# A change to a kernel

A Trainium2 kernel in raw Bass. Each change is traced through the code before it is run; then its result is given, and at the end why.

## The inputs

From the reference program:

~~~python
D_MODEL = 1024
BATCH = 1
SEQ = 128
DEPTH = 1
DEC_BATCH = 1
DEC_SEQ = 512
PAST_LEN = 128
GRID_W = 64
D_MIX = D_MODEL
N_HEADS_A = 8
HEAD_DIM_A = 64
D_ATT = N_HEADS_A * HEAD_DIM_A
WIN_R = 8
WIN_C = 16
Q_BLOCK = 128
D_RNN = D_MODEL // 4
RG_BLOCKS = 4
RG_BLK = D_RNN // RG_BLOCKS
RG_CONV = 4
RG_C = 8.0
D_HY = D_MODEL // 4
HY_ORDER = 2
HY_CONV = 3
POS_EMB_DIM = 33
FILTER_HIDDEN = 64
N_GROUPS = 4
EXPERTS_PER_GROUP = 4
N_EXPERTS = N_GROUPS * EXPERTS_PER_GROUP
D_EXPERT = 256
TOP_K = 2
D_IN = 3 * D_ATT + 2 * D_RNN + 3 * D_HY
ALPHA = (2.0 * DEPTH) ** 0.25
OUT_SCALE = (8.0 * DEPTH) ** -0.25
LN_EPS = 1e-5
F32 = jnp.float32
kernel_name = 'hybrid_natten_rglru_hyena_hmoe_step'
~~~

The reference program's inputs, by name, type and shape:

~~~text
x_prompt: float32 [1, 128, 1024]
x_sample: float32 [1, 512, 1024]
cache_k: float32 [1, 1, 128, 8, 64]
cache_v: float32 [1, 1, 128, 8, 64]
state_rglru: float32 [1, 1, 2, 256]
c: float32 [1, 1024]
c_ctx: float32 [1024]
w_mod: float32 [1, 1024, 6144]
b_mod: float32 [1, 6144]
w_in: float32 [1, 1024, 2816]
attn_rpb: float32 [1, 8, 15, 31]
rg_conv_w: float32 [1, 4, 256]
rg_conv_b: float32 [1, 256]
rg_wa: float32 [1, 2, 4, 64, 64]
rg_ba: float32 [1, 2, 256]
rg_wx: float32 [1, 2, 4, 64, 64]
rg_bx: float32 [1, 2, 256]
rg_lambda: float32 [1, 2, 256]
hy_conv_w: float32 [1, 3, 768]
hy_conv_b: float32 [1, 768]
hy_w1: float32 [1, 33, 64]
hy_b1: float32 [1, 64]
hy_w2: float32 [1, 64, 64]
hy_b2: float32 [1, 64]
hy_w3: float32 [1, 64, 1024]
hy_freq: float32 [1, 2, 64]
hy_decay: float32 [1, 4, 256]
hy_skip: float32 [1, 2, 256]
w_out: float32 [1, 1024, 1024]
ln1_g: float32 [1, 1024]
ln1_b: float32 [1, 1024]
router_wg: float32 [1, 1024, 4]
router_bg: float32 [1, 4]
router_we: float32 [1, 1024, 16]
router_be: float32 [1, 16]
moe_w_gate: float32 [1, 16, 1024, 256]
moe_w_up: float32 [1, 16, 1024, 256]
moe_w_down: float32 [1, 16, 256, 1024]
ln2_g: float32 [1, 1024]
ln2_b: float32 [1, 1024]
~~~

## The kernel

This version passes the check below. Parts that the changes do not touch are left out, as marked.

~~~python
import math
from contextlib import ExitStack
import numpy as np
import concourse.bass as bass
from concourse import mybir
P = 128
D = 1024
KT = D // P
NCTX, NLAT = 128, 512
NTOK = NCTX + NLAT
TT = NTOK // P
H, HD = 8, 64
GRID, ROWS = 64, 8
WIN_R, WIN_C = 8, 16
NHY = 256
NE, NG, EPG, FE = 16, 4, 4, 256
MIN_TILES = 2 * NTOK // P
MAX_TILES = 26
ALPHA = 2.0 ** 0.25
LN_EPS = 1e-5
HIDDEN = 64
FEATS = 33
WPC = 256
RING = 3
NMOD1 = 16
NMOD2 = 32
BIG = 1e30
DCPAD = 63
HALF = NTOK // 2
HROWS = (HALF - NCTX) // GRID
LATW = [256, 384, 384, 256]
KEY0 = [0, 0, 1, 2]
COLOFF = [0, -16, -16, -16]
_COLS = {}
def _layout():
    at = 0
    for name, n in (("b_mod", NMOD1), ("rg_cw", 8), ("rg_cb", 2), ("ba", 4), ("bx", 4), ("lam", 4), ("h0", 4),
                    ("hy_cw", 18), ("hy_cb", 6), ("hy_b1", 1), ("hy_b2", 1), ("freq", 2),
                    ("negt", 5), ("not0", 1), ("dc_lat", 1), ("ds_lat", 1), ("dc_ctx", 1), ("ds_ctx", 1),
                    ("iota4", 4), ("iota26", 26), ("even13", 13)):
        _COLS[name] = (at, n)
        at += n
    return at
NPAR = _layout()
def build(nc, t):
    F = mybir.dt.float32
    I32 = mybir.dt.int32
    ALU = mybir.AluOpType
    ACT = mybir.ActivationFunctionType
    AX = mybir.AxisListType
    V, S, G, T = nc.vector, nc.scalar, nc.gpsimd, nc.tensor
    ctx = ExitStack()
    with ctx:
        def sem(name):
            return ctx.enter_context(nc.semaphore(name))
        ARENA = 52900
        def split_view(name, at, *dims):
            with nc.sbuf_tensor(name + "_before", [P, at], F), \
                    nc.sbuf_tensor(name, [P, dims[0] * dims[1]], mybir.dt.float32r) as a:
                return a[:, :].rearrange("p (a b) -> p a b", a=dims[0])
        SM = 1504
        MTAT = SM + RING * KT * WPC
        UTLAT = MTAT + KT * NTOK + TT * D + 11264 + 4 * NTOK
        UTH = [split_view(f"u_high{k}", MTAT + k * NTOK, 1, NTOK)[:, 0, :] for k in range(KT)]
        UTL = [split_view(f"u_low{k}", UTLAT + k * NTOK, 1, NTOK)[:, 0, :] for k in range(KT)]
        WL = [split_view(f"w_low{q}", SM + q * KT * WPC, KT, WPC) for q in range(2)]
        WH = [split_view(f"w_high{q}", SM + 2 * KT * WPC + q * KT * P, KT, P) for q in range(2)]
        arena = ctx.enter_context(nc.sbuf_tensor("arena", [P, ARENA], F))
        eids = ctx.enter_context(nc.sbuf_tensor("expert_of_tile", [P, MAX_TILES], I32))
        npair = ctx.enter_context(nc.sbuf_tensor("tile_pairs", [P, 1], I32))
        slots = ctx.enter_context(nc.sbuf_tensor("slots", [P, 2 * TT], I32))
        tokid = ctx.enter_context(nc.sbuf_tensor("token_ids", [P, TT], I32))
        zeroid = ctx.enter_context(nc.sbuf_tensor("zero_ids", [P, MAX_TILES], I32))
        toks = ctx.enter_context(nc.sbuf_tensor("token_of_slot", [P, MAX_TILES], I32))
        tokc = ctx.enter_context(nc.sbuf_tensor("token_of_slot_now", [P, 2], I32))
        B = [ctx.enter_context(nc.psum_tensor(f"bank{i}", [P, 512], F)) for i in range(8)]
        class Region:
            def __init__(self, start, size):
                self.at, self.end = start, start + size
            def take(self, *dims):
                n = 1
                for d in dims:
                    n *= d
                a = arena[:, self.at:self.at + n]
                self.at += n
                assert self.at <= self.end, (self.at, self.end)
                if len(dims) == 2:
                    a = a.rearrange("p (a b) -> p a b", a=dims[0])
                elif len(dims) == 3:
                    a = a.rearrange("p (a b c) -> p a b c", a=dims[0], b=dims[1])
                return a
        base = Region(0, 1700)
        ident = base.take(P)
        upper = base.take(P)
        ones = base.take(P)
        params = base.take(NPAR)
        cond = base.take(KT, 2)
# ... lines 98 to 100 left out
        modc = base.take(2 * NMOD1)
# ... lines 102 to 115 left out
        MT = Region(MTAT, KT * NTOK).take(KT, NTOK)
        LATE = MTAT + KT * NTOK
        xr_ = Region(LATE, TT * D)
        X = xr_.take(TT, D)
        xr2 = Region(LATE, TT * D)
        HYT = xr2.take(TT, 3 * NHY)
        GATE = xr2.take(2, NTOK)
        h1 = Region(xr_.end, 11264)
        HC = h1.take(4, 512)
        HS = h1.take(4, 512)
        HDm = h1.take(512)
        HCc = h1.take(512)
        HSc = h1.take(512)
        HDc = h1.take(512)
        RT = h1.take(4, 2, NTOK)
        RTC = RT.rearrange("p a b c -> p (a b c)")
        UTF = RTC.rearrange("p (k n) -> p k n", k=KT)
        mrow1 = RTC[0:2, 0:P * NMOD1]
        mrow2 = RTC[0:2, 0:P * NMOD2]
        h2 = Region(xr_.end, 11264)
        BM = [h2.take(4, 384) for _ in range(2)]
        masks = h2.take(256 + 384 + 256)
        TS = [h2.take(512) for _ in range(2)]
        PR = [h2.take(512) for _ in range(2)]
        PTs = [h2.take(512) for _ in range(2)]
        OS = [h2.take(512) for _ in range(2)]
        assert h2.at + D <= h1.end
        ZERO = arena[:, h1.end - D:h1.end]
        f1 = Region(h1.end, 11532)
        EV = f1.take(TT, 512)
        OD = f1.take(TT, 512)
        WN = f1.take(D)
        HF = f1.take(NTOK)
        FA = f1.take(NTOK)
        FB = f1.take(NTOK)
# ... lines 151 to 155 left out
        NXR = NTOK + 6
        f2 = Region(h1.end, 11532)
        VC = arena[:, f2.at:f2.at + 4 * NTOK].rearrange("p (a b) -> p a b", a=4)
        assert UTLAT == f2.at + 4 * NTOK
        ZA = f2.take(TT, NHY)
        ZB = f2.take(TT, NHY)
        YA = f2.take(TT, NHY)
        YB = f2.take(TT, NHY)
        VT = f2.take(TT, 512)
        KTt = f2.take(4, NTOK)
        XRP = f2.take(2, NXR)
        NK = XRP.rearrange("p a b -> p (a b)")[:, 0:512]
        q_ = Region(f1.end, 20000)
        NHP = NTOK + 4
        qh = Region(q_.at, 4 * NHP)
        HYP = [qh.take(NHP) for _ in range(2)]
        HYC = [qh.take(NHP) for _ in range(2)]
        QT = q_.take(4, NTOK)
        q_.at = qh.end
        cKT = q_.take(4, P)
        cV = q_.take(512)
        XC = q_.take(2, NXR - 3)
# ... lines 178 to 202 left out
        LO = late.take(TT, 20)
# ... lines 204 to 206 left out
        MH, SL, SX = (late.take(TT, NE) for _ in range(3))
        TC, TI = (late.take(NE) for _ in range(2))
        EI = late.take(MAX_TILES, NE)
        EJ = late.take(MAX_TILES)
# ... lines 211 to 226 left out
        def ycols(ft):
            return YA[:, ft, :], YB[:, ft, :], ZA[:, ft, :], ZB[:, ft, :]
        def skz(i):
            return ZA[:, i, :]
        def col(name, i=0, rows=P):
            a = _COLS[name][0] + i
            return params[0:rows, a:a + 1]
# ... lines 234 to 239 left out
        piece_used = sem("piece_used")
# ... lines 241 to 291 left out
        m1_ev = sem("m1_ev")
        m1_mm = sem("m1_mm")
        mb_in = sem("mb_in")
        mr_ev = sem("mr_ev")
        mr_st = sem("mr_st")
# ... lines 297 to 372 left out
        mod_scr, u2_scr, tok_scr, y_scr = t["mod_scr"], t["u2_scr"], t["tok_scr"], t["y_scr"]
        hy0, xr0, gate0, q0, k0, v0 = 2048, 1536, 1792, 0, 512, 1024
        pieces = [("w_mod", WPC * i) for i in range(8)]
        pieces += [("w_in", hy0), ("w_in", hy0 + 256), ("w_in", hy0 + 512), ("w_in", xr0), ("w_in", gate0),
                   ("w_in", q0), ("w_in", q0 + 256), ("w_in", k0), ("w_in", k0 + 256),
                   ("w_in", v0), ("w_in", v0 + 256)]
        pieces += [("w_mod", 2048 + WPC * i) for i in range(16)]
        def wait_used(eng, p):
            if p < 8:
                eng.wait_ge(piece_used, p + 1)
            elif p < 19:
                eng.wait_ge(proj_mm, 2 * (p - 8) + 2)
            else:
                eng.wait_ge(piece_used, 8 + p - 18)
        slot_of = [n % 2 if 8 <= n < 19 else n % RING for n in range(len(pieces))]
        def wait_piece(eng, n):
            eng.wait_ge(ring_in[slot_of[n]], 16 * slot_of[:n + 1].count(slot_of[n]))
        def mod2_bank(p):
            return B[p % 3][0:2, 0:WPC]
        block = ctx.enter_context(nc.Block())
        @block.sync
        def _(eng):
            eng.wait_ge(ld_filt, 16 * 5)
            for n, (name, c0) in enumerate(pieces):
                former = [q for q in range(n) if slot_of[q] == slot_of[n]]
                if n == 20:
                    wait_used(eng, 18)
                elif former:
                    wait_used(eng, former[-1])
                eng.dma_start(ring[slot_of[n]][:, :, :],
                              t[name].rearrange("(k p) n -> p k n", p=P)[:, :, c0:c0 + WPC]
                              ).then_inc(ring_in[slot_of[n]], 16)
                if 3 <= n < 3 + TT:
                    i = n - 3
                    eng.dma_start(X[:, i, :], t["x"][i * P:(i + 1) * P, :]).then_inc(ld_x[i], 16)
            eng.wait_ge(hyo_mm, 2)
            eng.wait_ge(rg_fin, 1)
            for p in range(4):
                eng.dma_start(wo[p], t["w_out"].rearrange("(k p) n -> p k n", p=P)[:, :, p * WPC:(p + 1) * WPC]
                              ).then_inc(wo_in, 16)
            eng.wait_ge(yz_rdy, 1)
            for k in range(MIN_TILES, MAX_TILES):
                eng.dma_start(y_scr[k * P:(k + 1) * P, :], ZERO).then_inc(yz_st, 16)
            eng.wait_ge(ot_ev, 5)
            eng.wait_ge(hyo_ev, 4)
            eng.wait_ge(k_st, 48)
            eng.wait_ge(yz_st, 16 * (MAX_TILES - MIN_TILES))
            for i in range(TT):
                eng.dma_start(X1[:, i, :], t["x"][i * P:(i + 1) * P, :]).then_inc(ld_x[i], 16)
            eng.wait_ge(mix_mm, 2 * TT)
            eng.wait_ge(slots_rdy, 2)
            np_ = eng.value_load(npair[0:1, 0:1], min_val=1, max_val=MAX_TILES // 2)
            with eng.Fori(0, np_) as i:
                for j in range(2):
                    e = eng.value_load(eids[0:1, bass.ds(i * 2 + j, 1)], min_val=0, max_val=NE - 1)
                    row = eng.snap(e * D)
                    rowd = eng.snap(e * FE)
                    free = eng.snap(i * 2 + j + 1)
                    eng.wait_ge(gu_mm, free)
                    eng.dma_start(wgu[j][:, :, 0:FE],
                                  t["moe_w_gate"][bass.ds(row, D), :].rearrange("(k p) n -> p k n", p=P)
                                  ).then_inc(wgu_in[j], 16)
                    eng.dma_start(wgu[j][:, :, FE:2 * FE],
                                  t["moe_w_up"][bass.ds(row, D), :].rearrange("(k p) n -> p k n", p=P)
                                  ).then_inc(wgu_in[j], 16)
                    eng.wait_ge(tok_in, 16)
                    eng.wait_ge(dn_mm, free)
                    eng.dma_start(wdn[j][:, :, :],
                                  t["moe_w_down"][bass.ds(rowd, FE), :].rearrange("(k p) n -> p k n", p=P)
                                  ).then_inc(wdn_in[j], 16)
            for i in range(TT):
                if i < TT - 1:
                    eng.wait_ge(fin_rdy, i + 1)
                else:
                    eng.wait_ge(fin_last, 1)
                eng.dma_start(t["y"][i * P:(i + 1) * P, :], X1[:, i, :]).then_inc(out_st, 16)
            eng.wait_ge(out_st, 16 * TT)
# ... lines 450 to 452 left out
            def after(s, v=1):
                count[s] = count.get(s, 0) + v
                eng.wait_ge(s, count[s])
            def step(ins):
                ins.then_inc(po, 1)
                after(po)
# ... lines 459 to 469 left out
            def low_half(m):
                eng.wait_ge(wh_rdy, m + 1)
                w = slice((m % 2) * P, (m % 2 + 1) * P)
                s_ = slot_of[8 + m // 2]
                G.tensor_tensor(WL[s_][:, :, w], ring[s_][:, :, w], WH[m % 2].bitcast(F), ALU.subtract
                                ).then_inc(wl_rdy, 1)
# ... lines 476 to 572 left out
        def _(eng):
            count = {}
            def after(s, v=1):
                count[s] = count.get(s, 0) + v
                eng.wait_ge(s, count[s])
            def step(ins):
                ins.then_inc(ac, 1)
                after(ac)
            for dst, name in ((ident, "ident"), (upper, "upper"), (ones, "ones"), (params, "params"),
                              (cond, "cond"), (wrt, "wrt")):
                eng.dma_start(dst, t[name]).then_inc(ld_small, 16)
            eng.dma_start(brt, t["brt"].partition_broadcast(P)).then_inc(ld_small, 16)
            eng.dma_start(tokid[:, :], t["tokid"]).then_inc(ld_small, 16)
            eng.dma_start(feats[0:FEATS, :], t["feats"]).then_inc(ld_filt, 16)
            eng.dma_start(w1[0:FEATS, :], t["hy_w1"]).then_inc(ld_filt, 16)
            eng.dma_start(w2[0:HIDDEN, :], t["hy_w2"]).then_inc(ld_filt, 16)
            eng.dma_start(w3[0:HIDDEN, :], t["hy_w3"]).then_inc(ld_filt, 16)
            eng.dma_start(decay, t["decay"].partition_broadcast(P)).then_inc(ld_filt, 16)
            eng.wait_ge(ld_small, 16 * 8)
            S.activation(sig, cond, ACT.Tanh, scale=0.5).then_inc(cond_rdy, 1)
            after(cond_rdy)
            eng.wait_ge(sp_in, 1)
            S.activation(sp[:, 1, :], sp[:, 1, :], ACT.Exp, scale=-1.0).then_inc(sp_exp, 1)
            after(sp_exp)
            for layer in range(2):
                eng.wait_ge(filt_arg, layer + 1)
                S.activation(HF[0:HIDDEN, :], FA[0:HIDDEN, :], ACT.Sin).then_inc(filt_sin, 1)
                after(filt_sin)
                for b in (2 * layer, 2 * layer + 1):
                    eng.wait_ge(piece_used, 2 * b + 2)
                    S.activation(mrow1[:, 512 * b:512 * (b + 1)], B[4 + b][0:2, :], ACT.Copy).then_inc(m1_ev, 1)
                    after(m1_ev)
            eng.dma_start(dft, t["dft"]).then_inc(ld_dft, 16)
            eng.dma_start(cKT, t["cache_kT"]).then_inc(ld_attn, 16)
            eng.dma_start(cV, t["cache_v"]).then_inc(ld_attn, 16)
            eng.dma_start(rgw, t["rgw"]).then_inc(ld_attn, 16)
            eng.dma_start(skip, t["skip"].partition_broadcast(P)).then_inc(ld_attn, 16)
            eng.wait_ge(ld_filt, 16 * 5)
            step(S.activation(decay, decay, ACT.Abs))
# ... lines 612 to 616 left out
            def x_hat(tiles):
                eng.wait_ge(xhat_in, 1)
                for i in tiles:
                    S.activation(X[:, i, :], X[:, i, :], ACT.Identity, scale=rstd[:, i:i + 1], bias=nmr[:, i:i + 1]
                                 ).then_inc(xhat_rdy, 1)
                    after(xhat_rdy)
            def high_half(m):
                if m < 2:
                    eng.wait_ge(piece_used, 6)
                else:
                    eng.wait_ge(proj_mm, m - 1)
                wait_piece(eng, 8 + m // 2)
                S.activation(WH[m % 2], ring[slot_of[8 + m // 2]][:, :, (m % 2) * P:(m % 2 + 1) * P], ACT.Copy
                             ).then_inc(wh_rdy, 1)
# ... lines 631 to 676 left out
            def hyt_copy(c):
                eng.wait_ge(hyt_mm, c + 1)
                step(S.activation(HYT[:, 1:TT, c * P:(c + 1) * P],
                                  B[5][:, :].rearrange("p (t c) -> p t c", t=4), ACT.Copy))
                S.activation(HYT[:, 0, c * P:(c + 1) * P], B[6][:, 0:P], ACT.Copy).then_inc(hyt_ev, 1)
                after(hyt_ev)
            def rg_tanh(c):
                for m in range(4 * c, 4 * c + 4):
                    gate, e = (m % 4) // 2, m % 2
                    eng.wait_ge(rg_mm, m + 1)
                    if m == 4 * c and c == 1:
                        eng.wait_ge(rg_out, 1)
                    hb = hbias[:, 4 * gate + 2 * e + c:4 * gate + 2 * e + c + 1]
                    step(S.activation(RT[:, gate, e, NCTX:NTOK], B[7 if m % 2 == 0 else 0][:, :], ACT.Tanh,
                                      scale=0.5, bias=hb))
                    S.activation(RT[:, gate, e, 0:NCTX], B[5 + m % 2][:, 0:NCTX], ACT.Tanh,
                                 scale=0.5, bias=hb).then_inc(rg_th, 1)
                    after(rg_th)
            def rg_exp(c):
                eng.wait_ge(rg_la, c + 1)
                step(S.activation(RT[:, 2, :, :], RT[:, 0, :, :], ACT.Tanh, scale=-1.0))
                S.activation(RT[:, 0, :, :], RT[:, 0, :, :], ACT.Exp).then_inc(rg_au, 1)
                after(rg_au)
            def rg_root(c):
                eng.wait_ge(rg_q, c + 1)
                S.activation(RT[:, 2, :, :], RT[:, 2, :, :], ACT.Sqrt, scale=2.0).then_inc(rg_sq, 1)
                after(rg_sq)
# ... lines 704 to 759 left out
            eng.wait_ge(nk_ev, 1)
            eng.dma_start(t["new_k"], NK).then_inc(k_st, 16)
            eng.wait_ge(v_ev, TT)
            eng.dma_start(t["new_v"], VT[:, 0, :]).then_inc(k_st, 16)
            eng.wait_ge(rg_fin, 1)
            eng.dma_start(t["new_state"], hstate).then_inc(k_st, 16)
            eng.dma_start(mrow2, t["b_mod2"].partition_broadcast(2)).then_inc(mb_in, 16)
            eng.wait_ge(mr_ev, 16)
            eng.dma_start(mod_scr, mrow2).then_inc(mr_st, 16)
            for c in range(2):
                eng.wait_ge(hyo_mm, c + 1)
                step(S.activation(MT[:, 6 + c, NCTX:NTOK], B[3 + c][:, :], ACT.Copy))
                S.activation(MT[:, 6 + c, 0:NCTX], B[5 + c][:, 0:NCTX], ACT.Copy).then_inc(hyo_ev, 2)
                after(hyo_ev, 2)
            def ot_copy(blk):
                eng.wait_ge(ot_mm, blk + 1)
                src = B[6 + blk % 2]
                if blk == 0:
                    S.activation(MT[:, 0:4, 0:NCTX], src[:, :].rearrange("p (k c) -> p k c", k=4), ACT.Copy
                                 ).then_inc(ot_ev, 1)
                    after(ot_ev)
                else:
                    for k in range(4):
                        last = S.activation(
                            MT[:, k, NCTX:NTOK].rearrange("p (r c) -> p c r", r=ROWS)[:, 16 * (blk - 1):16 * blk, :],
                            src[:, k * P:(k + 1) * P].rearrange("p (c r) -> p c r", r=ROWS)[:, ::-1, :], ACT.Copy)
                    last.then_inc(ot_ev, 1)
                    after(ot_ev)
            for u in range(40 + 1):
                if u < 40:
                    w = P if u < 8 else LATW[(u - 8) // 8] + P
                    eng.wait_ge(mx_rdy, u + 1)
                    if u == 0:
                        eng.wait_ge(mr_st, 16)
                    if u >= 2:
                        eng.wait_ge(pt_mm, u - 1)
                    S.activation(PR[u % 2][:, 0:w], TS[u % 2][:, 0:w], ACT.Exp, bias=soft[:, 0, u:u + 1],
                                 accum_out=soft[:, 1, u:u + 1]).then_inc(p_rdy, 1)
                    after(p_rdy)
                if u >= 1:
# ... lines 800 to 803 left out
                        eng.wait_ge(pv_mm, q - 1)
                    S.activation(PTs[q % 2][:, 0:w], B[2 + q % 2][:, 0:w], ACT.Copy).then_inc(pt_ev, 1)
                    after(pt_ev)
                    if q % 8 == 7 and q >= 15:
                        ot_copy(q // 8 - 1)
            ot_copy(4)
            eng.wait_ge(mr_st, 16)
            eng.wait_ge(ot_ev, 5)
            eng.wait_ge(hyo_ev, 4)
            eng.wait_ge(k_st, 48)
            eng.wait_ge(yz_st, 16 * (MAX_TILES - MIN_TILES))
            for c in range(2):
                eng.dma_start(g1b[:, c, :], mod_scr[c, 0:D].partition_broadcast(P)).then_inc(ld_g1, 16)
            for dst, name in ((l1g, "ln1_g"), (l1b, "ln1_b"), (l2g, "ln2_g"), (l2b, "ln2_b")):
                eng.dma_start(dst, t[name].partition_broadcast(P)).then_inc(ld_late, 16)
            for m, dst in ((1, sh2b), (2, sc2b), (3, g2b)):
                for c in range(2):
                    if m == 3 and c == 1:
                        break
                    eng.dma_start(dst[:, c, :], mod_scr[c, m * D:(m + 1) * D].partition_broadcast(P)
                                  ).then_inc(ld_late, 16)
            eng.dma_start(g2b[:, 1, :], mod_scr[1, 3 * D:4 * D].partition_broadcast(P)).then_inc(ld_g2, 16)
            def u2t_copy(i):
                for b in range(2):
                    eng.wait_ge(u2t_mm, 2 * i + b + 1)
                    S.activation(U2T[:, 4 * b:4 * b + 4, i * P:(i + 1) * P],
                                 B[4 + b][:, :].rearrange("p (a b) -> p a b", a=4), ACT.Copy).then_inc(u2t_ev, 1)
                    after(u2t_ev)
# ... lines 832 to 854 left out
            with eng.Fori(0, np_) as i:
                for j in range(2):
                    xt_done = eng.snap(i * 2 + j + 3)
                    one = eng.snap(i * 2 + j + 1)
                    eng.wait_ge(xt_mm, xt_done)
                    eng.wait_ge(gu_mm, one)
                    S.activation(xgT[j][:, 0:4, :], B[2 * j][:, :].rearrange("p (a b) -> p a b", a=4), ACT.Copy
                                 ).then_inc(xt_evA, 1)
                for j in range(2):
                    done = eng.snap(i * 2 + j + 3)
                    one = eng.snap(i * 2 + j + 1)
                    eng.wait_ge(gu_mm, done)
                    eng.wait_ge(ht_mm, one)
                    S.activation(hh[j][:, 0, :], B[4 + j][:, 0:FE], ACT.Tanh, scale=0.5).then_inc(th_rdy, 1)
                for j in range(2):
                    done = eng.snap(i * 2 + j + 3)
                    one = eng.snap(i * 2 + j + 1)
                    eng.wait_ge(ht_mm, done)
                    eng.wait_ge(dn_mm, one)
                    S.activation(hT[j][:, :, :], B[6][:, 0:2 * P].rearrange("p (a b) -> p a b", a=2), ACT.Copy
                                 ).then_inc(ht_ev, 1)
# ... lines 876 to 885 left out
            def first_expert(i):
                eng.wait_ge(ga_in[i], 32)
                S.activation(ga[:, i, :], ga[:, i, :], ACT.Copy, scale=wts[:, i, 0:1]).then_inc(ga_w, 1)
                after(ga_w)
# ... lines 890 to 904 left out
        def _(eng):
            mm = T.matmul
            def piece(p):
                wait_piece(eng, p)
                return ring[slot_of[p]]
            def rows(w, dst):
                for k in range(KT):
                    last = mm(dst, cond[:, k, :], w[:, k, :], start=(k == 0), stop=(k == KT - 1))
                last.then_inc(piece_used, 1)
            eng.wait_ge(ld_filt, 16 * 5)
            eng.wait_ge(ld_small, 16 * 8)
            for layer in range(2):
                if layer:
                    eng.wait_ge(filt_sin, 1)
                w = w2[0:HIDDEN, :] if layer else w1[0:FEATS, :]
                x = HF[0:HIDDEN, :] if layer else feats[0:FEATS, :]
                mm(B[2 * layer][0:HIDDEN, :], w, x[:, NCTX:NTOK], start=True, stop=True)
                mm(B[2 * layer + 1][0:HIDDEN, 0:NCTX], w, x[:, 0:NCTX], start=True, stop=True).then_inc(filt_mm, 1)
                if layer == 0:
                    eng.wait_ge(modc_in, 1)
                for p in range(4 * layer, 4 * layer + 4):
                    rows(piece(p), B[4 + p // 2][0:2, WPC * (p % 2):WPC * (p % 2 + 1)])
            for b in range(4):
                eng.wait_ge(m1_ev, b + 1)
                for a in range(4 * b, 4 * b + 4):
                    last = T.transpose(B[0][:, 2 * a:2 * a + 2], mrow1[:, a * P:(a + 1) * P], ident[0:2, 0:2])
            last.then_inc(m1_mm, 1)
            eng.wait_ge(filt_sin, 2)
            for i in range(TT):
                if i >= 2:
                    eng.wait_ge(eo_win, i - 1)
                for c in range(2):
                    last = mm(B[4 + 2 * (i % 2) + c][:, :], HF[0:HIDDEN, i * P:(i + 1) * P],
                              w3[0:HIDDEN, 512 * c:512 * (c + 1)], start=True, stop=True)
                last.then_inc(h3_mm, 1)
# ... lines 940 to 942 left out
            g = 0
            def spec(lhs, parts, rows=P):
                nonlocal g
                if g >= 4:
                    eng.wait_ge(spec_ev, g - 3)
                for a, (l, r) in enumerate(zip(lhs, parts)):
                    last = mm(B[g % 4][0:rows, :], l, r, start=(a == 0), stop=(a == len(lhs) - 1))
                last.then_inc(spec_mm, 1)
                g += 1
# ... lines 952 to 973 left out
            def hyt(c):
                eng.wait_ge(hyc_rdy, c + 1)
                if c:
                    eng.wait_ge(hyt_ev, c)
                for i in range(TT):
                    a = 0 if i == 0 else 2 + P * i
                    dst = B[6][:, 0:P] if i == 0 else B[5][:, (i - 1) * P:i * P]
                    last = T.transpose(dst, HYC[c % 2][:, a:a + P], ident)
                last.then_inc(hyt_mm, 1)
            def rg_gates(c):
                for m in range(4 * c, 4 * c + 4):
                    gate, e = (m % 4) // 2, m % 2
                    if m >= 2:
                        eng.wait_ge(rg_th, m - 1)
                    w = rgw[:, 4 * gate + 2 * e + c, :]
                    mm(B[7 if m % 2 == 0 else 0][:, :], w, XC[:, c, 3 + NCTX:3 + NTOK], start=True, stop=True)
                    mm(B[5 + m % 2][:, 0:NCTX], w, XC[:, c, 0:NCTX], start=True, stop=True).then_inc(rg_mm, 1)
            for m in range(22):
                if m >= 2:
# ... lines 993 to 1014 left out
            for i in range(TT):
# ... lines 1016 to 1018 left out
                for c in range(4):
                    last = T.transpose(B[1 + i % 4][:, c * P:(c + 1) * P], VC[:, c, i * P:(i + 1) * P], ident)
                last.then_inc(v_mm, 1)
            eng.wait_ge(v_ev, TT)
            for c in range(4):
                last = T.transpose(B[1][:, c * P:(c + 1) * P], KTt[:, c, 0:NCTX], ident)
            last.then_inc(nk_mm, 1)
            def mod2(p0, p1):
                for p in range(p0, p1):
                    if p >= 3:
                        eng.wait_ge(mr_ev, p - 2)
                    rows(piece(19 + p), mod2_bank(p))
            def forward(o):
                for ft in range(5):
                    if o:
                        eng.wait_ge(z_next, 5)
                    bank = B[3 + ft]
                    if ft < 4:
                        for q, mat in ((0, Cm), (1, Sf if ft == 0 else Sm)):
                            cc = 0 if q and ft == 0 else ft * P
                            for a in range(4):
                                last = mm(bank[:, q * NHY:(q + 1) * NHY], mat[:, a, cc:cc + P],
                                          HYT[:, 1 + a, 0:NHY], start=(a == 0), stop=(a == 3))
                    else:
                        mm(bank[:, 0:NHY], Cc, HYT[:, 0, 0:NHY], start=True, stop=True)
                        last = mm(bank[:, NHY:2 * NHY], Sfc, HYT[:, 0, 0:NHY], start=True, stop=True)
                    last.then_inc(z_mm, 1)
            def inverse(o):
# ... lines 1047 to 1075 left out
            def scores(u):
                h = u % 8
                r = slice(64 * (h % 2), 64 * (h % 2) + 64)
                if u >= 2:
                    eng.wait_ge(s_read, u - 1)
                if u < 8:
                    last = mm(B[u % 2][:, 0:P], QT[r, h // 2, 0:NCTX], KTt[r, h // 2, 0:NCTX], start=True, stop=True)
                else:
                    b = u // 8 - 1
                    q = QT[r, h // 2, NCTX + (3 - b) * P:NCTX + (4 - b) * P]
                    k0_ = NCTX + KEY0[b] * P
                    mm(B[u % 2][:, 0:LATW[b]], q, KTt[r, h // 2, k0_:k0_ + LATW[b]], start=True, stop=True)
                    last = mm(B[u % 2][:, LATW[b]:LATW[b] + P], q, cKT[r, h // 2, :], start=True, stop=True)
                last.then_inc(s_mm, 1)
            def ptrans(u):
                nt = 1 if u < 8 else LATW[u // 8 - 1] // P + 1
                eng.wait_ge(p_rdy, u + 1)
                if u >= 2:
                    eng.wait_ge(pt_ev, u - 1)
                for a in range(nt):
                    last = T.transpose(B[2 + u % 2][:, a * P:(a + 1) * P], PR[u % 2][:, a * P:(a + 1) * P], ident)
                last.then_inc(pt_mm, 1)
            def pv(u):
# ... lines 1099 to 1108 left out
                for a, v in enumerate(vs):
                    last = mm(B[4 + blk % 2][:, h * HD:(h + 1) * HD], PTs[u % 2][:, a * P:(a + 1) * P], v,
                              start=(a == 0), stop=(a == len(vs) - 1))
                last.then_inc(pv_mm, 1)
            def otrans(blk):
                eng.wait_ge(o_rdy, blk + 1)
                if blk >= 2:
                    eng.wait_ge(ot_ev, blk - 1)
                for c in range(4):
                    last = T.transpose(B[6 + blk % 2][:, c * P:(c + 1) * P], OS[blk % 2][:, c * P:(c + 1) * P], ident)
                last.then_inc(ot_mm, 1)
            eng.wait_ge(mr_ev, 16)
            eng.wait_ge(hyo_ev, 4)
            scores(0)
            for u in range(40):
                if u < 39:
                    scores(u + 1)
                ptrans(u)
# ... lines 1127 to 1132 left out
            def u2trans(i):
                eng.wait_ge(u2_rdy, i + 1)
                for b in range(2):
                    if i:
                        eng.wait_ge(u2t_ev, 2 * i + b - 1)
                    for a in range(4):
                        last = T.transpose(B[4 + b][:, a * P:(a + 1) * P], U2[:, i, (4 * b + a) * P:(4 * b + a + 1) * P],
                                           ident)
                    last.then_inc(u2t_mm, 1)
            def logits(i):
                eng.wait_ge(u2t_ev, 2 * i + 2)
                for k in range(KT):
                    last = mm(B[6][:, 20 * i:20 * i + 20], U2T[:, k, i * P:(i + 1) * P], wrt[:, k, :],
                              start=(k == 0), stop=(k == KT - 1))
                last.then_inc(lg_mm, 1)
# ... lines 1148 to 1174 left out
            def hidden_transposed(i, j):
                done = eng.snap(i * 2 + j + 3)
                one = eng.snap(i * 2 + j + 1)
                eng.wait_ge(h_rdy, done)
                eng.wait_ge(ht_ev, one)
                for a in range(2):
                    last = T.transpose(B[6][:, a * P:(a + 1) * P], hh[j][:, 1, a * P:(a + 1) * P], ident)
                last.then_inc(ht_mm, 1)
# ... lines 1183 to 1187 left out
            with eng.Fori(0, np_) as i:
                for j in range(2):
                    one = eng.snap(i * 2 + j + 1)
                    rows = eng.snap(i * 16 + 16)
                    eng.wait_ge(y_evA, one)
                    eng.wait_ge(y_evB, one)
                    eng.wait_ge(xg_in[j], rows)
                    for a in range(KT):
                        last = T.transpose(B[2 * j + a // 4][:, (a % 4) * P:(a % 4 + 1) * P],
                                           xg[j][:, a * P:(a + 1) * P], ident)
                    last.then_inc(xt_mm, 1)
                for j in range(2):
                    one = eng.snap(i * 2 + j + 1)
                    win = eng.snap(i * 32 + 32)
                    eng.wait_ge(xt_evA, one)
                    eng.wait_ge(xt_evB, one)
                    eng.wait_ge(h_rdy, one)
                    eng.wait_ge(wgu_in[j], win)
                    for k in range(KT):
# ... lines 1207 to 1223 left out
        def _(eng):
            count = {}
            def after(s, v=1):
                count[s] = count.get(s, 0) + v
                eng.wait_ge(s, count[s])
            def step(ins):
                ins.then_inc(dv, 1)
                after(dv)
# ... lines 1232 to 1234 left out
            step(stt(sig, sig, 1.0, cond, ALU.add, ALU.mult))
            ts_(cond, sig, 0.5, None, ALU.mult).then_inc(modc_in, 1)
            after(modc_in)
            lam = params[:, _COLS["lam"][0]:_COLS["lam"][0] + 4]
# ... lines 1239 to 1256 left out
            hi = 6.28125
            for layer in range(2):
                eng.wait_ge(filt_mm, layer + 1)
                bcol, fcol = col("hy_b2" if layer else "hy_b1", 0, HIDDEN), col("freq", layer, HIDDEN)
                step(ts_(FA[0:HIDDEN, NCTX:NTOK], B[2 * layer][0:HIDDEN, :], bcol, fcol, ALU.add, ALU.mult))
                step(ts_(FA[0:HIDDEN, 0:NCTX], B[2 * layer + 1][0:HIDDEN, 0:NCTX], bcol, fcol, ALU.add, ALU.mult))
                step(ts_(FB[0:HIDDEN, :], FA[0:HIDDEN, :], 1.0 / (2 * math.pi), magic, ALU.mult, ALU.add))
                step(ts_(FB[0:HIDDEN, :], FB[0:HIDDEN, :], -magic, None, ALU.add))
                step(stt(FA[0:HIDDEN, :], FB[0:HIDDEN, :], -hi, FA[0:HIDDEN, :], ALU.mult, ALU.add))
                step(stt(FA[0:HIDDEN, :], FB[0:HIDDEN, :], -(2 * math.pi - hi), FA[0:HIDDEN, :], ALU.mult, ALU.add))
                ts_(FA[0:HIDDEN, :], FA[0:HIDDEN, :], 3.1415925, -3.1415925, ALU.min, ALU.max).then_inc(filt_arg, 1)
                after(filt_arg)
            eng.wait_ge(m1_mm, 1)
            bm = params[:, 0:NMOD1].unsqueeze(2).to_broadcast([P, NMOD1, 2])
            step(tt_(modc.rearrange("p (a b) -> p a b", b=2), B[0][:, 0:32].rearrange("p (a b) -> p a b", b=2), bm, ALU.add))
            ts_(modc[:, 16:32], modc[:, 16:32], 1.0, None, ALU.add).then_inc(modc_rdy, 1)
            after(modc_rdy)
            for i in range(TT):
                eng.wait_ge(win_rdy, i + 1)
                eng.wait_ge(h3_mm, i + 1)
                b0, b1 = B[4 + 2 * (i % 2)], B[5 + 2 * (i % 2)]
                step(tt_(EV[:, i, :], b0[:, :], WN[:, 0:512], ALU.mult))
                if i < 2:
                    stt(OD[:, i, :], b1[:, :], col("not0"), WN[:, 512:1024], ALU.mult, ALU.mult).then_inc(eo_win, 1)
                    after(eo_win)
                else:
# ... lines 1283 to 1289 left out
            def moments(x, i):
                step(V.bn_stats(stats[:, i, 0:6], x[:, 0:512]))
                step(V.bn_stats(stats[:, i, 6:12], x[:, 512:1024]))
                step(V.bn_aggr(mv[:, i, :], stats[:, i, :]))
                return ts_(rstd[:, i:i + 1], mv[:, i, 1:2], LN_EPS, None, ALU.add)
            def inverse_std(i):
                step(V.reciprocal(rstd[:, i:i + 1], rstd[:, i:i + 1]))
                return stt(nmr[:, i:i + 1], mv[:, i, 0:1], -1.0, rstd[:, i:i + 1], ALU.mult, ALU.mult)
            def normalise(dst, x, i, gain, bias):
                step(V.reciprocal(rstd[:, i:i + 1], rstd[:, i:i + 1]))
                step(stt(dst, x, mv[:, i, 0:1], gain, ALU.subtract, ALU.mult))
                return stt(dst, dst, rstd[:, i:i + 1], bias, ALU.mult, ALU.add)
# ... lines 1302 to 1316 left out
            def u_low(k):
                eng.wait_ge(uth_rdy, k + 1)
                tt_(UTL[k], UTF[:, k, :], UTH[k].bitcast(F), ALU.subtract).then_inc(utl_rdy, 1)
            for k in range(KT):
                eng.wait_ge(ut_mm, k + 1)
                ts_(UTF[:, k, 0:NCTX], B[7 if k % 2 == 0 else 0][:, 0:P], modc[:, 2 * (8 + k):2 * (8 + k) + 1],
                    modc[:, 2 * k:2 * k + 1], ALU.mult, ALU.add).then_inc(ut_ctx, 1)
                after(ut_ctx)
                if k:
                    u_low(k - 1)
            u_low(KT - 1)
            def taps(dst, src, width, wname, nk, wi, stride, bias):
                step(ts_(dst, src[:, 0:width], col(wname, wi), bias, ALU.mult, ALU.add))
                for k in range(1, nk):
                    last = stt(dst, src[:, k:k + width], col(wname, k * stride + wi), dst, ALU.mult, ALU.add)
                    if k < nk - 1:
                        step(last)
                return last
            def rg_chunk(c):
# ... lines 1336 to 1363 left out
                eng.wait_ge(gel_in, 2)
                stt(XC[:, c, 0:NTOK], RT[:, 2, 0, :], 0.5, GATE[:, c, :], ALU.mult, ALU.mult).then_inc(rg_out, 1)
                after(rg_out)
            for m in range(18):
# ... lines 1368 to 1416 left out
            rg_chunk(1)
            eng.wait_ge(rg_out, 2)
            eng.wait_ge(proj_mm, 22)
            V.tensor_copy(MT[:, 4:6, :], XC[:, :, 0:NTOK]).then_inc(rg_fin, 1)
            after(rg_fin)
            def mod2_rows(p0, p1):
                eng.wait_ge(mb_in, 16)
                for p in range(p0, p1):
                    eng.wait_ge(piece_used, 8 + p + 1)
                    dst = mrow2[:, WPC * p:WPC * (p + 1)]
                    one = 1.0 if 8 <= p < 12 else 0.0
                    stt(dst, mod2_bank(p), one, dst, ALU.add, ALU.add).then_inc(mr_ev, 1)
                    after(mr_ev)
            for o in range(2):
                for ft in range(5):
                    eng.wait_ge(z_mm, 5 * o + ft + 1)
                    ya, yb, za, zb = ycols(ft)
                    a, b = B[3 + ft][:, 0:NHY], B[3 + ft][:, NHY:2 * NHY]
                    oc = slice(o * NHY, (o + 1) * NHY)
                    if ft < 4:
                        hc, hs, hd = HC[:, ft, oc], HS[:, ft, oc], (HDm[:, oc] if ft == 0 else HC[:, ft, oc])
# ... lines 1438 to 1458 left out
            for u in range(40 + 2):
                if u < 40:
                    w = P if u < 8 else LATW[u // 8 - 1] + P
                    eng.wait_ge(s_mm, u + 1)
                    if u >= 2:
                        eng.wait_ge(p_rdy, u - 1)
                    if u < 8:
                        if u == 0:
                            eng.wait_ge(y_rdy, 10)
                            eng.wait_ge(mr_st, 16)
                        V.tensor_copy(TS[u % 2][:, 0:P], B[u % 2][:, 0:P]).then_inc(s_read, 1)
                        after(s_read)
                    else:
                        g = (u - 8) // 4
                        eng.wait_ge(bm_rdy, g + 1)
                        lw = w - P
# ... lines 1475 to 1480 left out
                if u >= 2 and (u - 2) % 8 == 7:
# ... lines 1482 to 1486 left out
                    tt_(OS[blk % 2].rearrange("p (h d) -> p h d", h=H), B[4 + blk % 2][:, :].rearrange("p (h d) -> p h d", h=H),
                        soft[:, 2, 8 * blk:8 * blk + 8].unsqueeze(2).to_broadcast([P, H, HD]), ALU.mult).then_inc(o_rdy, 1)
                    after(o_rdy)
            for i in range(TT):
# ... lines 1491 to 1514 left out
            def bc(a, m=4):
                return a.unsqueeze(2).to_broadcast([P, TT, m])
            def first_max(src, hot, mx, tmp, tmp1):
                step(V.tensor_reduce(mx, src, AX.X, ALU.max))
                step(tt_(hot, src, bc(mx), ALU.is_ge))
                step(stt(tmp, hot, -64.0, i4, ALU.mult, ALU.add))
                step(V.tensor_reduce(tmp1, tmp, AX.X, ALU.min))
                step(tt_(hot, tmp, bc(tmp1), ALU.is_equal))
# ... lines 1523 to 1579 left out
            with eng.Fori(0, np_) as i:
                for j in range(2):
                    done = eng.snap(i * 2 + j + 3)
                    one = eng.snap(i * 2 + j + 1)
                    eng.wait_ge(xt_mm, done)
                    eng.wait_ge(gu_mm, one)
                    V.tensor_copy(xgT[j][:, 4:8, :], B[2 * j + 1][:, :].rearrange("p (a b) -> p a b", a=4)
                                  ).then_inc(xt_evB, 1)
                for j in range(2):
                    one = eng.snap(i * 2 + j + 1)
                    eng.wait_ge(th_rdy, one)
                    stt(hh[j][:, 0, :], hh[j][:, 0, :], 1.0, B[4 + j][:, 0:FE], ALU.add, ALU.mult).then_inc(hg_rdy, 1)
                    eng.wait_ge(hg_rdy, one)
                    stt(hh[j][:, 1, :], hh[j][:, 0, :], 0.5, B[4 + j][:, FE:2 * FE], ALU.mult, ALU.mult).then_inc(h_rdy, 1)
                for j in range(2):
                    done = eng.snap(i * 2 + j + 3)
# ... lines 1596 to 1615 left out
    def tables(L):
        k = np.arange(L)
        ang = 2.0 * np.pi * ((k[:, None] * k[None, :]) % (2 * L)) / (2 * L)
        return np.cos(ang), np.sin(ang), 1.0 - 2.0 * (k % 2)
    out = []
    c, s, alt = tables(NLAT)
    tiles = lambda m: m.reshape(4, P, -1).transpose(1, 0, 2).reshape(P, -1)
# ... lines 1623 to 1634 left out
def features():
    out = []
    for L in (NCTX, NLAT):
        pos = np.arange(L, dtype=np.float32)
        tl = np.linspace(0.0, 1.0, L, dtype=np.float32)
        bands = (FEATS - 1) // 2
        f = np.linspace(1e-4, bands - 1, bands, dtype=np.float32)
        ang = np.float32(2.0 * math.pi / L) * pos[:, None] * f[None, :]
        out.append(np.concatenate([tl[:, None], np.cos(ang), -np.sin(ang)], -1).T)
    return np.ascontiguousarray(np.concatenate(out, 1).astype(np.float32))
def window_masks():
    out = []
    for b in (0, 1, 3):
        qc = 16 * b + 15 - np.arange(P) // ROWS
        kc = 16 * KEY0[b] + np.arange(LATW[b]) // ROWS
        start = np.clip(qc - WIN_C // 2, 0, GRID - WIN_C)
        inside = (kc[None, :] >= start[:, None]) & (kc[None, :] < start[:, None] + WIN_C)
        out.append(np.where(inside, 0.0, -BIG))
    return np.concatenate(out, 1).astype(np.float32)
def kernel(**inputs):
# ... lines 1655 to 1658 left out
    def cols(x):
        return x.reshape(-1, P).T
    def pad64(x):
        return np.concatenate([x.reshape(1, -1).T, np.zeros((P - HIDDEN, x.size // HIDDEN), f32)], 0)
# ... lines 1663 to 1666 left out
    rep = lambda v: np.tile(np.asarray(v, f32)[None, :], (P, 1))
# ... lines 1668 to 1678 left out
    params = np.concatenate([parts[n].astype(f32) for n in _COLS], 1)
# ... lines 1680 to 1710 left out
    for name, v in host.items():
        v = np.ascontiguousarray(v)
        arrays["in_" + name] = v
        t[name] = nc.dram_tensor("in_" + name, v.shape, mybir.dt.from_np(v.dtype), kind="ExternalInput").ap()
    F = mybir.dt.float32
    outs = {"y": (NTOK, D), "new_k": (P, H * HD), "new_v": (P, H * HD), "new_state": (P, 4)}
    for name, shape in outs.items():
        t[name] = nc.dram_tensor("out_" + name, shape, F, kind="ExternalOutput").ap()
    for name, shape, dt in (("mod_scr", (2, P * NMOD2), F), ("u2_scr", (NTOK, D), F), ("y_scr", (MAX_TILES * P, D), F),
                            ("tok_scr", (MAX_TILES * P, 1), mybir.dt.int32)):
        t[name] = nc.dram_tensor(name, shape, dt, kind="Internal").ap()
# ... lines 1722 to 1727 left out
~~~

## The check

Each version is built for the chip and then run in the instruction-level simulator with its race detector on. The run must end, and the outputs must be finite and agree with the reference within bounds. A version can fail by a data race, a semaphore race, a deadlock, NaN or inf, wrong values, a read of memory that it has not written, or a refusal by the build. The simulator fills memory that was never written with NaN and refuses most reads of bytes that still belong to an earlier tile. The race detector takes semaphore waits and drains, with what follows from them, as order. Queue order serves between TensorE's matmuls and transposes, except in the row-tile case below; on another engine it does not order a compute instruction's write after an earlier compute instruction's read, whatever the distance. It also counts as data races, when nothing orders them, two engines on one PSUM bank and 32-partition quadrant, reads included; two matmuls from different row tiles of one tiling mode into one bank and quadrant; and two Pool instructions in which different Q7 cores both read or both write the same 16 partitions, the cores being counted from each operand's start partition. A wait on an engine's compute instruction covers its earlier compute instructions. Most reads of SBUF or PSUM bytes last written under another tensor's name are refused, padding included.

## Change 1, to the kernel above

~~~diff
--- before.py
+++ after.py
@@ -130,8 +130,8 @@
         RT = h1.take(4, 2, NTOK)
         RTC = RT.rearrange("p a b c -> p (a b c)")
         UTF = RTC.rearrange("p (k n) -> p k n", k=KT)
-        mrow1 = RTC[0:2, 0:P * NMOD1]
-        mrow2 = RTC[0:2, 0:P * NMOD2]
+        mrow1 = [RTC[32 * g:32 * g + 2, 0:P * NMOD1 // 2] for g in range(2)]
+        mrow2 = [RTC[32 * g:32 * g + 2, 0:P * NMOD2 // 2] for g in range(2)]
         h2 = Region(xr_.end, 11264)
         BM = [h2.take(4, 384) for _ in range(2)]
         masks = h2.take(256 + 384 + 256)
@@ -387,8 +387,10 @@
         slot_of = [n % 2 if 8 <= n < 19 else n % RING for n in range(len(pieces))]
         def wait_piece(eng, n):
             eng.wait_ge(ring_in[slot_of[n]], 16 * slot_of[:n + 1].count(slot_of[n]))
-        def mod2_bank(p):
-            return B[p % 3][0:2, 0:WPC]
+        def mod1_bank(p, g):
+            return B[4 + p // 4][32 * g:32 * g + 2, P * (p % 4):P * (p % 4 + 1)]
+        def mod2_bank(p, g):
+            return B[p % 3][32 * g:32 * g + 2, 0:P]
         block = ctx.enter_context(nc.Block())
         @block.sync
         def _(eng):
@@ -598,9 +600,10 @@
                 eng.wait_ge(filt_arg, layer + 1)
                 S.activation(HF[0:HIDDEN, :], FA[0:HIDDEN, :], ACT.Sin).then_inc(filt_sin, 1)
                 after(filt_sin)
-                for b in (2 * layer, 2 * layer + 1):
-                    eng.wait_ge(piece_used, 2 * b + 2)
-                    S.activation(mrow1[:, 512 * b:512 * (b + 1)], B[4 + b][0:2, :], ACT.Copy).then_inc(m1_ev, 1)
+                for g in range(2):
+                    eng.wait_ge(piece_used, 4 * layer + 4)
+                    S.activation(mrow1[g][:, 512 * layer:512 * (layer + 1)], B[4 + layer][32 * g:32 * g + 2, :], ACT.Copy
+                                 ).then_inc(m1_ev, 1)
                     after(m1_ev)
             eng.dma_start(dft, t["dft"]).then_inc(ld_dft, 16)
             eng.dma_start(cKT, t["cache_kT"]).then_inc(ld_attn, 16)
@@ -763,9 +766,14 @@
             eng.dma_start(t["new_v"], VT[:, 0, :]).then_inc(k_st, 16)
             eng.wait_ge(rg_fin, 1)
             eng.dma_start(t["new_state"], hstate).then_inc(k_st, 16)
-            eng.dma_start(mrow2, t["b_mod2"].partition_broadcast(2)).then_inc(mb_in, 16)
-            eng.wait_ge(mr_ev, 16)
-            eng.dma_start(mod_scr, mrow2).then_inc(mr_st, 16)
+            for g in range(2):
+                for r in range(2):
+                    eng.dma_start(mrow2[g][r:r + 1, :].rearrange("o (p n) -> o p n", n=P),
+                                  t["b_mod2"].rearrange("(o p h n) -> h o p n", o=1, h=2, n=P)[g]).then_inc(mb_in, 16)
+            eng.wait_ge(mr_ev, 32)
+            for g in range(2):
+                eng.dma_start(mod_scr.rearrange("r (p h n) -> h r p n", h=2, n=P)[g],
+                              mrow2[g].rearrange("r (p n) -> r p n", n=P)).then_inc(mr_st, 16)
             for c in range(2):
                 eng.wait_ge(hyo_mm, c + 1)
                 step(S.activation(MT[:, 6 + c, NCTX:NTOK], B[3 + c][:, :], ACT.Copy))
@@ -790,7 +798,7 @@
                     w = P if u < 8 else LATW[(u - 8) // 8] + P
                     eng.wait_ge(mx_rdy, u + 1)
                     if u == 0:
-                        eng.wait_ge(mr_st, 16)
+                        eng.wait_ge(mr_st, 32)
                     if u >= 2:
                         eng.wait_ge(pt_mm, u - 1)
                     S.activation(PR[u % 2][:, 0:w], TS[u % 2][:, 0:w], ACT.Exp, bias=soft[:, 0, u:u + 1],
@@ -807,7 +815,7 @@
                     if q % 8 == 7 and q >= 15:
                         ot_copy(q // 8 - 1)
             ot_copy(4)
-            eng.wait_ge(mr_st, 16)
+            eng.wait_ge(mr_st, 32)
             eng.wait_ge(ot_ev, 5)
             eng.wait_ge(hyo_ev, 4)
             eng.wait_ge(k_st, 48)
@@ -909,7 +917,8 @@
                 return ring[slot_of[p]]
             def rows(w, dst):
                 for k in range(KT):
-                    last = mm(dst, cond[:, k, :], w[:, k, :], start=(k == 0), stop=(k == KT - 1))
+                    for g in range(2):
+                        last = mm(dst[g], cond[:, k, :], w[:, k, g * P:(g + 1) * P], start=(k == 0), stop=(k == KT - 1))
                 last.then_inc(piece_used, 1)
             eng.wait_ge(ld_filt, 16 * 5)
             eng.wait_ge(ld_small, 16 * 8)
@@ -923,11 +932,12 @@
                 if layer == 0:
                     eng.wait_ge(modc_in, 1)
                 for p in range(4 * layer, 4 * layer + 4):
-                    rows(piece(p), B[4 + p // 2][0:2, WPC * (p % 2):WPC * (p % 2 + 1)])
-            for b in range(4):
-                eng.wait_ge(m1_ev, b + 1)
-                for a in range(4 * b, 4 * b + 4):
-                    last = T.transpose(B[0][:, 2 * a:2 * a + 2], mrow1[:, a * P:(a + 1) * P], ident[0:2, 0:2])
+                    rows(piece(p), [mod1_bank(p, g) for g in range(2)])
+            for b in range(2):
+                eng.wait_ge(m1_ev, 2 * b + 2)
+                for a in range(8 * b, 8 * b + 8):
+                    r = slice(32 * (a % 2), 32 * (a % 2) + 2)
+                    last = T.transpose(B[0][:, 2 * a:2 * a + 2], mrow1[a % 2][:, (a // 2) * P:(a // 2 + 1) * P], ident[r, r])
             last.then_inc(m1_mm, 1)
             eng.wait_ge(filt_sin, 2)
             for i in range(TT):
@@ -1026,8 +1036,8 @@
             def mod2(p0, p1):
                 for p in range(p0, p1):
                     if p >= 3:
-                        eng.wait_ge(mr_ev, p - 2)
-                    rows(piece(19 + p), mod2_bank(p))
+                        eng.wait_ge(mr_ev, 2 * (p - 2))
+                    rows(piece(19 + p), [mod2_bank(p, g) for g in range(2)])
             def forward(o):
                 for ft in range(5):
                     if o:
@@ -1117,7 +1127,7 @@
                 for c in range(4):
                     last = T.transpose(B[6 + blk % 2][:, c * P:(c + 1) * P], OS[blk % 2][:, c * P:(c + 1) * P], ident)
                 last.then_inc(ot_mm, 1)
-            eng.wait_ge(mr_ev, 16)
+            eng.wait_ge(mr_ev, 32)
             eng.wait_ge(hyo_ev, 4)
             scores(0)
             for u in range(40):
@@ -1420,13 +1430,14 @@
             V.tensor_copy(MT[:, 4:6, :], XC[:, :, 0:NTOK]).then_inc(rg_fin, 1)
             after(rg_fin)
             def mod2_rows(p0, p1):
-                eng.wait_ge(mb_in, 16)
+                eng.wait_ge(mb_in, 64)
                 for p in range(p0, p1):
                     eng.wait_ge(piece_used, 8 + p + 1)
-                    dst = mrow2[:, WPC * p:WPC * (p + 1)]
                     one = 1.0 if 8 <= p < 12 else 0.0
-                    stt(dst, mod2_bank(p), one, dst, ALU.add, ALU.add).then_inc(mr_ev, 1)
-                    after(mr_ev)
+                    for g in range(2):
+                        dst = mrow2[g][:, P * p:P * (p + 1)]
+                        stt(dst, mod2_bank(p, g), one, dst, ALU.add, ALU.add).then_inc(mr_ev, 1)
+                        after(mr_ev)
             for o in range(2):
                 for ft in range(5):
                     eng.wait_ge(z_mm, 5 * o + ft + 1)
@@ -1465,7 +1476,7 @@
                     if u < 8:
                         if u == 0:
                             eng.wait_ge(y_rdy, 10)
-                            eng.wait_ge(mr_st, 16)
+                            eng.wait_ge(mr_st, 32)
                         V.tensor_copy(TS[u % 2][:, 0:P], B[u % 2][:, 0:P]).then_inc(s_read, 1)
                         after(s_read)
                     else:
~~~

### Trace

1. The hunks in order.
 - `mrow1`, `mrow2`: from one view on partitions 0-1 to two views each, on partitions 0-1 and 32-33, of 1024 and 2048 columns of `RTC`.
 - `mod1_bank`, `mod2_bank`: PSUM outputs on partitions 32g..32g+1, 128 columns. Pieces 0-7 use B[4], B[5]; the later ones use B[p%3].
 - Scalar: copies into `mrow1[g]`, `m1_ev`, `piece_used` thresholds.
 - Scalar DMAs: four bias loads (`mb_in`), two stores (`mr_st`), wait `mr_ev` 32.
 - Scalar waits on `mr_st`: 16 to 32, twice.
 - Tensor: `rows` issues two matmuls per k; new destinations; transposes into B[0] from `mrow1[a % 2]` with `ident[r, r]`.
 - Tensor `mod2`: waits `2 * (p - 2)`. Later wait `mr_ev` 32.
 - Vector `mod2_rows`: `mb_in` 64, two `stt` per piece. Vector wait `mr_st` 32.

2. Shapes of the views. `RTC` has 4*2*640 = 5120 columns. `mrow1[g]` takes 16*128/2 = 1024 and `mrow2[g]` takes 32*128/2 = 2048, both inside it. No allocation grows.

3. Matmuls in `rows`. `last = mm(dst[g], cond[:, k, :], w[:, k, g * P:(g + 1) * P], ...)` has K = 128, M = 2, N = 128. The output starts at partition 0 or 32, so the column tile is 0 or 32, both legal starts. Do the two interleaved groups clear each other's bits? For k=0, g=0 starts in quadrant 0 and g=1 starts in quadrant 1. The Trainium skill's PSUM page says that `first_mm` clears bits over the bank times the written quadrants, and that groups in different quadrants of one bank are independent. When piece 1 starts at columns 128-255 of B[4], it clears the bits of piece 0 but not its data, and piece 0 is finished. Both column tiles use all 128 rows, so they are not different row tiles. The values are right.

4. The first-layer copies. Layer 0: pieces 0-3 go to B[4] columns 0, 128, 256, 384. Scalar waits `piece_used` 4, then copies B[4][0:2] and B[4][32:34], 512 columns, to `mrow1[g][:, 0:512]`. Layer 1: pieces 4-7 go to B[5], wait 8, columns 512:1024. Tensor is by then writing B[5], not B[4], so no bank is shared. `piece_used` rises on the last matmul, g=1 k=7, which covers the earlier ones. `m1_ev` reaches 2, then 4. Ring release per piece still counts one increment per piece.

5. Index of the transposes. Piece p, half g, holds column block a = 2p + g. The read is `mrow1[a % 2][:, (a // 2) * P:...]`, so a=5 reads view 1, block 2, which is piece 2's second half. For b=0, a = 0..7 needs blocks 0-3, ordered by `m1_ev` 2; for b=1, a = 8..15 needs blocks 4-7, ordered by `m1_ev` 4. `ident[32:34, 32:34]` is a 2 by 2 identity. The output B[0] columns 2a..2a+1 match the reader `B[0][:, 0:32]`. The mapping is correct.

6. Row tiles of the same transposes. For a=0, `r = slice(0, 2)`: data and identity start at partition 0, K = 2, so row tile 0. For a=1, `r = slice(32, 34)`: both operands start at partition 32, so row tile 32. Both have K = 2 and 128 output partitions, hence one tiling mode with 32-row tiles. Both write `B[0][:, 2 * a:2 * a + 2]`: a=0 writes columns 0-1 and a=1 writes columns 2-3, of the same bank in all four quadrants. Is anything between them? The only wait in the loop is `eng.wait_ge(m1_ev, 2 * b + 2)`, ahead of a=0 and again ahead of a=8. Nothing separates a=0 from a=1, nor 1 from 2, up to 7; likewise 8 to 15. The skill's PSUM page says that different row tiles cannot access one bank at the same time and that software must synchronise them; disjoint columns do not help. The check names exactly this pair as a data race, and queue order does not serve across row tiles. The old loop read partitions 0-1 for every a, so it had one row tile.

7. Comparison with `scores`. There `r` starts at 64*(h % 2), with h = u % 8, and the output is B[u % 2]. Even u uses row tile 0 in B[0], odd u row tile 64 in B[1]. Each row tile has its own bank, so that code has no such pair. The finding of step 6 is specific to the new loop.

8. Bias loads. `mrow2[g][r:r + 1, :]` becomes [1, 16, 128]. `b_mod2` of 4096 values, seen as (1, 16, 2, 128) with h first, gives [1, 16, 128]. Dim 0 of the SBUF side is one partition and later dims stay in its row. Four loads give `mb_in` 64, the full total, so no early completion can satisfy it. The loads follow `rg_fin`, as before, and the old view touched the same columns. The shape of `b_mod2` is set in omitted lines of `kernel`; the old `partition_broadcast(2)` into a 4096-wide row agrees with a flat vector.

9. Second-part rows. Piece p increments `mr_ev` twice. Tensor at p=3 reuses B[0] and waits for 2, which is piece 0 drained; at p=15 it waits for 26, which is piece 12 drained. Vector waits `piece_used` 9+p and reads B[p%3] at partitions 0 or 32, with its SBUF row in the same quadrant. The total is 32, equal to the changed waits. The stores, [2, 16, 128] on both sides, send block 2p+g to its place, and `mr_st` totals 32 ahead of attention's reuse of the region. This part closes.

10. Weighing. The arithmetic, counts and access patterns hold, and no operand looks illegal. The fault is in the first transposes: a=0 and a=1 reach bank 0 from row tiles 0 and 32 with no semaphore between them. It does not depend on the schedule, and it comes early in the run, before any output is produced. The forecast is a data race reported on PSUM bank 0.

Verdict before the run: it fails with a data race (chance of passing: 4 in 100).

### Result

The version failed with a data race.

~~~text
PsumBankConflict: PSUM bank conflict (core 0): PE WRITE(bank0) and the earlier PE WRITE(bank0) both use PSUM bank 0, partitions 0-31, and nothing orders them: the earlier instruction is PE instruction #133 and engine PE is only synchronized with PE instructions through #84. PSUM collision: two Tensor Engine matmuls from different row tiles (stationary operands at SBUF partitions 0 and 32, tiling mode 32x128) write the same PSUM bank quadrant (partitions 0-127 and 0-127) without ordering. The PE array runs different row tiles of one tiling mode concurrently; on trn2 this is NRT error 1004 (PSUM_COLLISION) at 4 or more fp32 columns per matmul and silently wrong sums at 1-2 columns.
Prior Instruction I-1842 :  PE Matmult wait:S[m1_ev]>=2 out=[dt.float32@bank0_set:[[512, 128], [1, 2]]] in=[dt.float32@arena_set:[[52900, 2], [1, 2]], dt.float32@arena_set+24032:[[52900, 2], [1, 128]]] start_tensor_calc=True stop_tensor_calc=True is_transpose=True tile_size=(32, 128) tile_position=(0, 0) 
Current Instruction I-1843 :  PE Matmult out=[dt.float32@bank0_set+2:[[512, 128], [1, 2]]] in=[dt.float32@arena_set+1692832:[[52900, 2], [1, 2]], dt.float32@arena_set+1716832:[[52900, 2], [1, 128]]] start_tensor_calc=True stop_tensor_calc=True is_transpose=True tile_size=(32, 128) tile_position=(32, 0) 
~~~

## Trying a fix

Step 6 found this: I-1842 is a=0, row tile 0, bank0 columns 0-1; I-1843 is a=1, row tile 32, columns 2-3, unordered. Giving each row tile its own bank, B[a % 2], removes the pair without new semaphores; the Vector reader must follow.

~~~diff
--- before.py
+++ after.py
@@ -938,5 +938,5 @@
                 for a in range(8 * b, 8 * b + 8):
                     r = slice(32 * (a % 2), 32 * (a % 2) + 2)
-                    last = T.transpose(B[0][:, 2 * a:2 * a + 2], mrow1[a % 2][:, (a // 2) * P:(a // 2 + 1) * P], ident[r, r])
+                    last = T.transpose(B[a % 2][:, 2 * a:2 * a + 2], mrow1[a % 2][:, (a // 2) * P:(a // 2 + 1) * P], ident[r, r])
             last.then_inc(m1_mm, 1)
             eng.wait_ge(filt_sin, 2)
@@ -1279,5 +1279,7 @@
             eng.wait_ge(m1_mm, 1)
             bm = params[:, 0:NMOD1].unsqueeze(2).to_broadcast([P, NMOD1, 2])
-            step(tt_(modc.rearrange("p (a b) -> p a b", b=2), B[0][:, 0:32].rearrange("p (a b) -> p a b", b=2), bm, ALU.add))
+            for g in range(2):
+                step(tt_(modc.rearrange("p (a b) -> p a b", b=2)[:, g::2, :],
+                         B[g][:, 0:32].rearrange("p (a b) -> p a b", b=2)[:, g::2, :], bm[:, g::2, :], ALU.add))
             ts_(modc[:, 16:32], modc[:, 16:32], 1.0, None, ALU.add).then_inc(modc_rdy, 1)
             after(modc_rdy)
~~~

Row tile 0 now writes only B[0] and row tile 32 only B[1]. The wait on filt_sin 1 follows Vector's layer-0 read of B[1]. The reader takes the eight written column pairs of each bank, behind m1_mm. Reuse of B[1] comes after the eo_win waits, which follow the reads. The risks are the stepped slices, one extra Vector step, and faults in the untested second part, including left-out waits on changed counts. Chance of passing: 84 in 100.

The patched version passed the check.

The run confirms that one bank per row tile clears the race, and that the simulator accepts the stepped reads and the untested second part; the patched version was not run on a chip. It cures the fault and adds no order between the transposes. It gives up nothing of the change, and costs the use of B[1] and a second Vector step. No other printed place needs mending.

## Why change 1 failed

The rule comes from the stated check and from the Trainium skill's page on PSUM: different row tiles of one tiling mode may not write one bank and quadrant at once, disjoint columns included. Before the change every transpose of this loop read partitions 0-1, one row tile, so queue order was enough. A chip would be at risk too: each output has 2 fp32 columns, the range where the skill reports silently wrong sums. This kernel on a chip is not run.

The trace in hindsight. The forecast before the run was right, and step 6 decided it. Step 7 rightly set `scores` apart, since each parity of u has its own bank. Step 8 leaned on left-out lines of `kernel` for the shape of `b_mod2`. The patched version keeps the column-tile matmuls, the `mr_ev` and `mr_st` totals and the bias DMAs, which settles those doubts for the simulator only.

To carry over. When a change moves the SBUF rows of small-K matmuls or transposes to other 32-partition starts, check the bank and quadrants of every pair of outputs that only queue order separates, neighbours or not: where different row tiles of one tiling mode would share a bank and quadrant, they need separate banks, separate quadrants or real ordering, even where their columns are disjoint.
